# A change to a kernel

A Trainium2 kernel in raw Bass. Each change is traced through the code before it is run; then its result is given, and at the end why.

## The inputs

From the reference program:

~~~python
D_MODEL = 1024
BATCH = 1
SEQ = 1024
DEPTH = 1
MIX_WIDTH = D_MODEL
PLE_DIM = 256
DA_WIDTH = MIX_WIDTH // 2
DA_HEADS = 4
DA_V_DIM = DA_WIDTH // DA_HEADS
DA_HEAD_DIM = DA_V_DIM // 2
ROT_DIM = DA_HEAD_DIM // 4
ROPE_THETA = 500000.0
Q_BLOCK = 128
HG_WIDTH = MIX_WIDTH - DA_WIDTH
HG_HEADS = 4
HG_KEY_DIM = HG_WIDTH // HG_HEADS
HG_VAL_DIM = HG_WIDTH // HG_HEADS
CHUNK = 64
D_FF = 2816
CONV_WIDTH = 3
EPS = 1e-6
IN_SPLIT_SIZES = (
    DA_HEADS * 2 * DA_HEAD_DIM,
    DA_HEADS * 2 * DA_HEAD_DIM,
    DA_HEADS * DA_V_DIM,
    HG_HEADS * HG_KEY_DIM,
    HG_HEADS * HG_KEY_DIM,
    HG_HEADS * HG_KEY_DIM,
    HG_HEADS * HG_VAL_DIM,
    HG_HEADS * HG_VAL_DIM,
)
IN_COLS = sum(IN_SPLIT_SIZES)
IN_SPLIT_POINTS = tuple(int(c) for c in np.cumsum(IN_SPLIT_SIZES)[:-1])
HEAD_DIM = 64
CONV_HEADS = 4
ATTN_HEADS = 8
SGU_HEADS = 4
CONV_W = CONV_HEADS * HEAD_DIM
ATTN_W = ATTN_HEADS * HEAD_DIM
SGU_W = SGU_HEADS * HEAD_DIM
D_MIX = CONV_W + ATTN_W + SGU_W
def setup_inputs(seed=0):
    out = dict(first_inputs(seed))
    for name, value in second_inputs(seed + 1).items():
        if name != "x":
            out[name + "_2"] = value
    return out
def setup_inputs(seed=0):
    import zlib
    import numpy as np
    out = dict(_drawn_inputs(seed))
    spreads = {}
    factors = {'lam_q1': 64.0,
     'hg_lb_gamma': 3.104,
     'ffn_conv_b': 5.149,
     'norm_ple_g': 6.537,
     'q_norm_g_2': 5.144,
     'k_norm_g_2': 7.132,
     'sgu_norm_g_2': 6.376,
     'sgu_b_2': 4.696,
     'norm3_g_2': 36.358}
    for name, (base, spread) in spreads.items():
        noise = np.random.default_rng([zlib.crc32(name.encode()), seed]).standard_normal(out[name].shape)
        drawn = base * np.exp(spread * noise) if base else spread * noise
        out[name] = jnp.asarray(drawn.astype(out[name].dtype))
    for name, factor in factors.items():
        out[name] = (out[name] * factor).astype(out[name].dtype)
    return out
~~~

## The kernel

This version passes the check below. Parts that the changes do not touch are left out, as marked.

~~~python
from contextlib import ExitStack
import numpy as np
import concourse.bass as bass
from concourse import mybir
F32 = mybir.dt.float32
F32R = mybir.dt.float32r
I32 = mybir.dt.int32
ALU = mybir.AluOpType
ACT = mybir.ActivationFunctionType
AX_X = mybir.AxisListType.X
P = 128
T = 1024
HALF = 512
KT = 8
# ... lines 15 to 25 left out
TWO_PI = 2.0 * np.pi
# ... lines 27 to 43 left out
U_DA = 0
# ... lines 45 to 71 left out
N_MIX = 0
# ... lines 73 to 86 left out
Q_MIX, Q_FFN, Q_PLE, Q_1, Q_2, Q_3 = range(0, 6 * KT, KT)
MAGIC = 1.5 * 2.0**23
_c2 = np.floor((TWO_PI - 6.28125) * 2.0**20) / 2.0**20
TURN = (6.28125, float(_c2), float(np.float32(TWO_PI - 6.28125 - _c2)))
def half_no(u, hf):
    return 2 * u + hf + 1
# ... lines 93 to 110 left out
def bass_two_blocks(nc, io):
    ctx = ExitStack()
    with ctx:
        def at(name, cols, off, dt=F32, parts=P):
            shape = [parts, *cols] if isinstance(cols, tuple) else [parts, cols]
            return nc.alloc_sbuf_tensor_at(name, shape, dt, offset=SBUF_BASE + off)
        def sem(name):
            return ctx.enter_context(nc.semaphore(name))
        KB = 1024
        a_hi = at("a_hi", (KT, T), 0, F32R)
        a_lo = at("a_lo", (KT, T), 32 * KB, F32R)
# ... lines 122 to 125 left out
        w_raw = at("w_raw", (2, T), 160 * KB)
        w_hi = at("w_hi", (2, T), 168 * KB, F32R)
        w_lo = at("w_lo", (2, T), 176 * KB, F32R)
        rstd = at("rstd", T, 184 * KB)
        TMP = 188 * KB
        pad_a = at("pad_a", (2, 1032), TMP)
        sq = at("sq", (2, 1032), TMP)
        c_buf = at("c_buf", T, TMP + 8256)
        ss = at("ss", T, TMP + 8256 + 4096)
        CST = TMP + 8256 + 8192
        ident = at("ident", P, CST)
        cst = at("cst", 8, CST + 512)
        vec = at("vec", NVEC, CST + 544)
        VEC_END = CST + 544 + (4 * NVEC + 31) // 32 * 32
        der = at("der", NDER, VEC_END)
        sm = at("sm", (4, 32), VEC_END + (4 * NDER + 31) // 32 * 32)
        SM_END = VEC_END + (4 * NDER + 31) // 32 * 32 + 512
# ... lines 143 to 149 stand in the diff
        dkk = [at(f"dkk{m}", T, S0 + (53 + 4 * m) * KB, F32R) for m in range(2)]
        dkl = [at("dkl_even", T, S0 + 4 * KB, F32R), at("dkl_odd", T, 148 * KB, F32R)]
        dv = at("dv", T, S0 + 8 * KB)
        dvt = at("dvt", (KT, P), S0 + 12 * KB)
        de = at("de", (2, 2, T), S0 + 16 * KB)
        dwt = at("dwt", (2, HALF), S0 + 32 * KB)
        dtmp = at("dtmp", T, S0 + 36 * KB)
        cosm = at("cosm", T, S0 + 40 * KB)
        sinm = at("sinm", T, S0 + 44 * KB)
# ... lines 159 to 165 stand in the diff
        hv = at("hv", T, S0 + 12 * KB)
        hg = at("hg", T, S0 + 16 * KB)
        hvt = at("hvt", (KT, P), S0 + 20 * KB)
        hk = at("hk", (2, T), S0 + 24 * KB)
        hd = at("hd", (2, T), S0 + 32 * KB)
        hqt = at("hqt", (2, HALF), S0 + 40 * KB)
# ... lines 172 to 181 left out
        sz = at("sz", (4, HALF), S0 + 16 * KB)
        sl = at("sl", (4, HALF), S0 + 24 * KB)
        sp = at("sp", (4, HALF), S0 + 32 * KB)
        sph = at("sph", (4, HALF), S0 + 40 * KB, F32R)
        spl = at("spl", (4, HALF), S0 + 48 * KB, F32R)
        sw = at("sw", (4, HALF), S0 + 56 * KB)
# ... lines 188 to 199 left out
        emb = [at(f"emb{k}", T, S0 + (4 * k if k < 6 else 8 + 4 * k) * KB) for k in range(KT)]
        fsq = at("fsq", (2, T), S0 + 40 * KB)
        fss = at("fss", (2, T), S0 + 48 * KB)
        ps = ctx.enter_context(nc.psum_tensor("ps", [P, 8, HALF], F32))
# ... lines 204 to 209 stand in the diff
        w_split = sem("w_split")
        acc_full = sem("acc_full")
        acc_free = sem("acc_free")
        x_in = [sem(f"x_in{k}") for k in range(KT)]
        x_out = sem("x_out")
        out_done = sem("out_done")
        h_hi = sem("h_hi")
        h_lo = sem("h_lo")
        sq_ready = sem("sq_ready")
        ss_ready = sem("ss_ready")
# ... lines 220 to 226 left out
        act_step = sem("act_step")
        x_done = sem("x_done")
        xf_ready = sem("xf_ready")
        fx_ready = sem("fx_ready")
# ... lines 231 to 236 stand in the diff
        swapped = sem("swapped")
        qk_ready = sem("qk_ready")
        v_tr = sem("v_tr")
        v_ready = sem("v_ready")
# ... lines 241 to 310 left out
        e_out = sem("e_out")
        block = ctx.enter_context(nc.Block())
        @block.sync
        def _(sp_):
# ... lines 315 to 326 stand in the diff
                    sp_.wait_ge(w_split, u - 1)
                    sp_.dma_start(w_raw[:, s, 0:cols[s]],
                                  src[bass.ds(2 * i + s, 1), :, 0:cols[s]].rearrange("u p n -> (u p) n")
                                  ).then_inc(w_in[s], 16)
                if u0 == 0:
                    with sp_.Fori(1, n // 2, 1) as i:
                        for s in range(2):
                            load(i, s, u0 + 2 * i + s)
                else:
                    with sp_.Fori(0, n // 2, 1) as i:
                        for s in range(2):
                            load(i, s, u0 + 2 * i + s)
            weights("w_mix", U_DA, U_OUT)
            weights("w_out", U_OUT, KT)
            for gi, n in enumerate(GROUPS1):
# ... lines 342 to 346 left out
            for gi, n in enumerate(GROUPS2):
# ... lines 348 to 350 left out
            sp_.wait_ge(out_done, 16 * KT)
        @block.gpsimd
        def _(pool):
# ... lines 354 to 366 stand in the diff
                if u0 == 0:
                    for s in range(2):
                        one_unit(s, s, 0, True)
# ... lines 370 to 376 left out
            split(U_DA, U_GU[0])
            for gi, n in enumerate(GROUPS1):
# ... lines 379 to 381 left out
            for gi, n in enumerate(GROUPS2):
                split(U_F1[gi], n)
                split(U_F2[gi], KT, (n * P, n * P))
            split(U_PLE2, NE + KT)
# ... lines 386 to 401 stand in the diff
                for k in range(nk):
                    if wait_k:
                        wait_k(k)
                    k_step(u, hf, k, s, hi, lo, nk)
            def fill(slot):
                for u, hf, k in slot:
                    k_step(u, hf, k, u % 2, a_hi, a_lo, KT)
            def gemm(u, s, hi, lo, nk, wait_k=None):
                gemm_half(u, 0, s, hi, lo, nk, wait_k)
                gemm_half(u, 1, s, hi, lo, nk)
            def gemm_loop(u0, n, hi, lo, nk, wait_k=None, first=0):
                with pe.Fori(first, n // 2, 1) as i:
                    for s in range(2):
                        gemm(u0 + 2 * i + s, s, hi, lo, nk, wait_k if s == 0 else None)
            def st_sums(src, rhs, ncol, first=0, more=False):
                for c in range(KT):
                    last = mm(ps[:, 7, first + c * ncol:first + (c + 1) * ncol], src[:, c * P:(c + 1) * P],
                              rhs, start=True, stop=True)
                if not more:
                    last.then_inc(st_sum, 1)
            def st_bcast(n, ncol, bank, first=0, more=False):
                pe.wait_ge(st_inv, n + 1)
                rows_ = P // ncol
                for c in range(KT):
                    for j in range(ncol):
                        at_ = first + ncol * c + j
                        lhs = sm[:, 3, at_:at_ + 1].to_broadcast([P, rows_])
                        last = mm(ps[rows_ * j:rows_ * (j + 1), bank + c // 4, (c % 4) * P:(c % 4 + 1) * P],
                                  lhs, ident[:, :], start=True, stop=True)
                if not more:
                    last.then_inc(st_bc, 1)
            def transposes(src, bank, done):
                for c in range(KT):
                    last = nc.tensor.transpose(ps[:, bank + c // 4, (c % 4) * P:(c % 4 + 1) * P],
                                               src[:, c * P:(c + 1) * P], ident[:, :])
                last.then_inc(done, 1)
            def normed_unit(n, q0, u0, ss_count):
                gemm_half(u0, 0, 0, a_hi, a_lo, KT, lambda k: pe.wait_ge(h_lo, q0 + k + 1))
                pe.wait_ge(ss_ready, ss_count)
                st_sums(ss, one, 1)
                gemm_half(u0, 1, 0, a_hi, a_lo, KT)
                st_bcast(n, 1, 5)
            pe.wait_ge(param_in, 48)
            pe.wait_ge(lam_ready, 1)
# ... lines 446 to 452 stand in the diff
                    if g > 0:
                        pe.wait_ge(exp_done, 2 * (g - 1) + m + 1)
                    r, t = slice(64 * m, 64 * m + 64), slice(qt * P, (qt + 1) * P)
                    for hf in range(2):
                        c = slice(hf * HALF, (hf + 1) * HALF)
                        out = ps[:, 2 + 2 * m + hf, :]
                        mm(out, dqs[m][:, t], dkk[m][:, c], start=True, stop=False)
                        last = mm(out, dqs[m][r, t], dkl[h % 2][r, c], start=False, stop=True)
                    last.then_inc(scored, 1)
            def weigh(h, qt, slot0, slot1):
                g = KT * h + qt
                pe.wait_ge(w_ready, g + 1)
                for r in range(2):
                    if g or r:
                        pe.wait_ge(wt_ready, 2 * g + r)
                    for c in range(4):
                        last = nc.tensor.transpose(ps[:, 6, c * P:(c + 1) * P],
                                                   de[:, g % 2, 0, (4 * r + c) * P:(4 * r + c + 1) * P],
                                                   ident[:, :])
                    last.then_inc(w_tr, 1)
# ... lines 473 to 475 left out
                for c in range(KT):
                    if c % 4 == 0:
                        pe.wait_ge(wt_ready, 2 * g + c // 4 + 1)
                    last = mm(ps[:, 7, (qt % 4) * P:(qt % 4 + 1) * P], dvt[:, c, :],
# ... lines 480 to 495 stand in the diff
                        last = mm(ps[:, 2 + 2 * t + hf, :], swapm[:, :],
                                  dq[h % 2][:, t, hf * HALF:(hf + 1) * HALF], start=True, stop=True)
                    last.then_inc(swapped, 1)
                if h:
                    pe.wait_ge(o_sq, h)
                    st_sums(ang, one, 1)
                    gemm_half(u + 2, 0, (u + 2) % 2, a_hi, a_lo, KT)
                    st_bcast(N_DA + h - 1, 1, 6)
                    gemm_half(u + 2, 1, (u + 2) % 2, a_hi, a_lo, KT)
                pe.wait_ge(qk_ready, 2 * h + 1)
                pe.wait_ge(acc_free, half_no(u + 2, 1))
                transposes(dv, 2, v_tr)
# ... lines 508 to 517 left out
            for h in range(HEADS):
# ... lines 519 to 525 left out
                pe.wait_ge(acc_free, half_no(u + 3, 1))
# ... lines 527 to 529 left out
                for c in range(KT):
                    last = mm(ps[:, 4 + c // 4, (c % 4) * P:(c % 4 + 1) * P], hd[:, 0, c * P:(c + 1) * P],
                              hq[h % 2][:, c * P:(c + 1) * P], start=True, stop=True)
                last.then_inc(lvl_mm, 1)
                gemm_half(u + 4, 1, (u + 4) % 2, a_hi, a_lo, KT)
                for l in range(2 * LEVELS):
# ... lines 536 to 538 left out
                    for c in range(KT):
                        last = mm(ps[:, 4 + l % 2, c * 64:(c + 1) * 64], hkt[:, l % 2, c * P:(c + 1) * P],
                                  hqt[:, l % 2, c * 64:(c + 1) * 64], start=True, stop=True)
                    last.then_inc(lvl_mm, 1)
                    fill(slots[l])
                for d in range(2):
# ... lines 545 to 555 left out
                    for c in range(KT):
                        last = mm(ps[:, 4 + c // 4, (c % 4) * P:(c % 4 + 1) * P], hkd[:, c, :],
                                  hvt[:, c, :], start=True, stop=True)
                    last.then_inc(kv_mm, 1)
# ... lines 560 to 563 left out
                for c in range(KT):
# ... lines 565 to 570 left out
                    for n, (lhs, rhs) in enumerate(parts):
                        last = mm(ps[:, 6 + c // 4, (c % 4) * P:(c % 4 + 1) * P], lhs, rhs,
                                  start=(n == 0), stop=(n == len(parts) - 1))
                last.then_inc(ho_mm, 1)
# ... lines 575 to 577 left out
            def mixed_out(u0, f0):
                gemm_half(u0, 0, 0, b_hi, b_lo, KT, lambda k: pe.wait_ge(f_lo, f0 + k + 1))
# ... lines 580 to 594 left out
            def embedding(n, q0, u0, turn):
                per = KT // NE
                for v in range(NE):
                    u = u0 + v
                    pe.wait_ge(w_split, u + 1)
                    for t in range(per):
                        for hf in range(2):
                            e = 2 * (per * v + t) + hf
                            if e >= 3:
                                pe.wait_ge(e_out, 2 * KT * turn + e - 2)
# ... lines 605 to 607 left out
                            for k in range(PT):
                                if e == 0:
                                    pe.wait_ge(p_lo, 2 * turn + k + 1)
# ... lines 611 to 614 left out
                                last = mm(out, w_lo[:, u % 2, w], b_hi[:, 6 + k, c], start=False,
                                          stop=(k == PT - 1))
                            if t < per - 1 or hf == 0:
                                last.then_inc(e_mm, 1)
                    last.then_inc(acc_full, 2)
                    if v == 0:
                        pe.wait_ge(ss_ready, q0 + KT)
                        st_sums(ss, one, 1)
                st_bcast(n, 1, 5)
                pe.wait_ge(h_lo, q0 + KT)
                gemm_loop(u0 + NE, KT, a_hi, a_lo, KT)
            embedding(N_PLE, Q_PLE, U_PLE, 0)
            gemm_half(U_SB, 0, 0, a_hi, a_lo, KT, lambda k: pe.wait_ge(h_lo, Q_1 + k + 1))
            pe.wait_ge(ss_ready, Q_1 + KT)
# ... lines 629 to 632 left out
            for c in range(KT):
                last = mm(ps[:, 2 + c // 4, (c % 4) * P:(c % 4 + 1) * P], sm[:, 0, c:c + 1].to_broadcast([P, P]),
                          ident[:, :], start=True, stop=True)
            last.then_inc(st_bc, 1)
            def piece(p, n):
                return NPC * p + n
            def logits(p, n):
# ... lines 640 to 645 left out
                mm(ps[:, 2 + s % 2, c0:], sk[p % 2][r, 1, i * P:(i + 1) * P],
                   sk[p % 2][r, 0, th * HALF + c0:(th + 1) * HALF], start=True, stop=True).then_inc(z_mm, 1)
            def suffix(p, n, which):
# ... lines 649 to 651 left out
                first = which == 0 and i == 4 * th + 3
# ... lines 653 to 658 left out
                for m, part in enumerate((sph, spl)):
                    last = mm(ps[:, 4 + hh, c0:], tri[:, which, :], part[:, s % 4, c0:],
                              start=(first and m == 0), stop=(m == 1), skip_group_check=True)
                if which == 0:
                    last.then_inc(suf_mm, 1)
            def values(p, n):
# ... lines 665 to 673 left out
                last = mm(ps[:, 6 + hh, c0:], svt[:, i, :], sw[:, s % 4, c0:], start=(i == 4 * th + 3),
                          stop=(i == 0), skip_group_check=True)
                last.then_inc(so_mm, 1)
            pe.wait_ge(tri_ready, 2)
            gemm(U_SB + 1, 1, a_hi, a_lo, KT)
            for p in range(HEADS):
# ... lines 680 to 693 left out
                pe.wait_ge(acc_free, half_no(u + 2, 1))
# ... lines 695 to 715 left out
            def gate_mix(j):
# ... lines 717 to 719 left out
                for hh in range(2):
                    for c in range(KT):
                        last = mm(ps[:, 4 + 2 * hh + c // 4, (c % 4) * P:(c % 4 + 1) * P], gvt[:, j, c, :],
                                  gw[:, 2 * j + hh, :], start=True, stop=True)
                last.then_inc(gs_mm, 1)
# ... lines 725 to 747 left out
            for gi, n in enumerate(GROUPS2):
# ... lines 749 to 752 left out
                else:
                    gemm_loop(U_F1[gi], n, a_hi, a_lo, KT)
# ... lines 755 to 759 left out
        def _(dve):
            tt = nc.vector.tensor_tensor
            ts = nc.vector.tensor_scalar
            stt = nc.vector.scalar_tensor_tensor
            steps = [0]
            def step(ins):
                ins.then_inc(dve_step, 1)
                steps[0] += 1
                dve.wait_ge(dve_step, steps[0])
            def col(name, j=0, n=1):
# ... lines 770 to 783 stand in the diff
                    leave_half(u, hf, dsts[u - u0])
            def prep(q, k, gain, xk):
                dve.wait_ge(h_hi, q + k + 1)
                stt(a_lo[:, k, :], xk, gain, a_hi[:, k, :].bitcast(F32), ALU.mult,
                    ALU.subtract).then_inc(h_lo, 1)
                dve.wait_ge(sq_ready, q + k + 1)
                if q + k:
                    dve.wait_ge(ss_ready, q + k)
                tt(ss[:, :], ss[:, :], sq[:, k % 2, 0:T], ALU.add).then_inc(ss_ready, 1)
            def st_inverse(n, ncols, scale):
                dve.wait_ge(st_sum, n + 1)
                ts(sm[:, 1, 0:ncols], ps[:, 7, 0:ncols], scale, EPS, ALU.mult, ALU.add).then_inc(st_var, 1)
# ... lines 796 to 798 left out
            step(tt(dcol("fin_n1", 0, 8), col("final", 0, 8), col("norm1", 0, 8), ALU.mult))
            step(ts(dcol("subln"), col("subln"), 1.0 - LAMBDA_INIT, None, ALU.mult))
            step(ts(dcol("qn"), col("qn"), 0.125, None, ALU.mult))
            step(tt(dcol("lamp"), col("lam", 0), col("lam", 1), ALU.mult))
            tt(dcol("lamp", 1), col("lam", 2), col("lam", 3), ALU.mult).then_inc(lam_ready, 1)
# ... lines 804 to 809 stand in the diff
            step(tt(dcol("lb", 0, 8), dcol("g0", 0, 8), dcol("g1", 0, 8), ALU.mult))
            step(ts(dcol("omlb", 0, 8), dcol("lb", 0, 8), -1.0, 1.0, ALU.mult, ALU.add))
# ... lines 812 to 840 stand in the diff
                    dve.wait_ge(scored, 2 * g + m + 1)
                    step(nc.vector.reduce_max(rows[:, m, 0:1], banks(2 + 2 * m), AX_X))
                    if g:
                        dve.wait_ge(exp_done, 2 * (g - 1) + m + 1)
                    ts(rows[:, m, 1:2], rows[:, m, 0:1], -0.125, None, ALU.mult).then_inc(max_ready, 1)
            def combine(h, qt):
# ... lines 847 to 851 left out
                step(ts(de[:, r, 0, :], de[:, r, 0, :], rows[:, r, 4:5], None, ALU.mult))
                stt(de[:, r, 0, :], de[:, r, 1, :], rows[:, r, 6:7], de[:, r, 0, :], ALU.mult,
                    ALU.add).then_inc(w_ready, 1)
            def rotate(h, t):
                dve.wait_ge(swapped, 2 * h + t + 1)
                qk = dq[h % 2][:, t, :]
                step(tt(dtmp[:, :], banks(2 + 2 * t), sinm[:, :], ALU.mult))
                step(tt(qk, qk, cosm[:, :], ALU.mult))
                tt(qk, qk, dtmp[:, :], ALU.add).then_inc(qk_ready, 1)
                dve.wait_ge(qk_ready, 2 * h + t + 1)
            def low(h, t):
                dve.wait_ge(qk_high, 2 * h + t + 1)
                for m in range(2):
                    r, o = slice(64 * m, 64 * m + 64), slice(64 * (1 - m), 64 * (1 - m) + 64)
                    hi = (dkk if t else dqs)[m][r, :].bitcast(F32)
# ... lines 867 to 908 left out
            for h in range(HEADS):
# ... lines 910 to 915 left out
                for d in range(2):
                    j = HEADS * d + h
                    dve.wait_ge(sig_done, 4 * h + 2 * d + 2)
                    ts(hd[:, d, :], hd[:, d, :], dcol("omlb", j), dcol("lb", j), ALU.mult,
                       ALU.add).then_inc(f_ready, 1)
# ... lines 921 to 930 left out
                tt(hd[:, 0, :], hk[:, 0, :], hk[:, 1, :], ALU.add).then_inc(qk_lvl, 1)
# ... lines 932 to 948 left out
                def distances(l):
# ... lines 950 to 954 left out
                    tt(chunks(hd[:, d, :], size), b, b[:, :, ref:ref + 1].to_broadcast([P, T // size, size]),
                       ALU.subtract).then_inc(d_ready, 1)
# ... lines 957 to 993 left out
                for d in range(2):
# ... lines 995 to 997 left out
                    tt(chunks(hd[:, d, :], P), b, b[:, :, ref:ref + 1].to_broadcast([P, KT, P]),
                       ALU.subtract).then_inc(d_ready, 1)
# ... lines 1000 to 1005 left out
                for d in range(2):
# ... lines 1007 to 1010 left out
                    for a, c in zip(order[:-1], order[1:]):
                        kv = ps[:, 4 + a // 4, (a % 4) * P:(a % 4 + 1) * P]
                        dst = hk[:, d, c * P:(c + 1) * P]
# ... lines 1014 to 1032 left out
            def split_mix(f0, m0):
                dve.wait_ge(mix_ready, m0 + KT)
                for k in range(KT):
                    dve.wait_ge(f_hi, f0 + k + 1)
                    tt(b_lo[:, k, :], mix[:, k, :], b_hi[:, k, :].bitcast(F32),
                       ALU.subtract).then_inc(f_lo, 1)
            def add_to_x(u, k):
                for hf in range(2):
                    c = slice(hf * HALF, (hf + 1) * HALF)
                    dve.wait_ge(acc_full, half_no(u, hf))
                    tt(x[:, k, c], ps[:, hf, :], x[:, k, c], ALU.add).then_inc(acc_free, 1)
            def out_projection(u0, f0, m0, turn, q, gain):
                split_mix(f0, m0)
                step(nc.vector.memset(ss[:, :], 0.0))
                for k in range(KT):
                    dve.wait_ge(x_in[k], 16 * turn)
                    add_to_x(u0 + k, k)
                    dve.wait_ge(acc_free, half_no(u0 + k, 1))
                    prep(q, k, col(gain, k), x[:, k, :])
            def down(u0, last, q=0, gain=None):
                if not last:
                    with dve.Fori(0, KT, 1) as i:
                        for hf in range(2):
                            dve.wait_ge(acc_full, half_no(u0 + i, hf))
# ... lines 1057 to 1089 left out
            def remainder(f, s, j, first):
                dve.wait_ge(f_hi, f + 1)
                lo = b_lo[:, bass.ds(j, 1), :].rearrange("p a b -> p (a b)")
                hi = b_hi[:, bass.ds(j, 1), :].rearrange("p a b -> p (a b)").bitcast(F32)
# ... lines 1094 to 1123 left out
            def embedding(u0, turn, rs):
# ... lines 1125 to 1129 left out
                for k in range(KT):
# ... lines 1131 to 1140 left out
                    tt(x[:, k, :], x[:, k, :], c_buf[:, :], ALU.add).then_inc(x_done, 1)
                    dve.wait_ge(x_done, KT * turn + k + 1)
# ... lines 1143 to 1152 left out
            ts(sm[:, 1, 0:8], ps[:, 7, 0:8], 1.0 / T, EPS, ALU.mult, ALU.add).then_inc(st_var, 1)
# ... lines 1154 to 1158 left out
            ts(sm[:, 1, 0:8], sm[:, 1, 0:8], EPS, None, ALU.add).then_inc(st_var, 1)
# ... lines 1160 to 1171 left out
            def z_leaves(p, n):
# ... lines 1173 to 1177 left out
                nc.vector.tensor_copy(sz[:, s % 4, c0:], ps[:, 2 + s % 2, c0:]).then_inc(z_out, 1)
# ... lines 1179 to 1190 left out
            def sp_low(p, n):
# ... lines 1192 to 1197 left out
                tt(spl[:, s % 4, c0:], sp[:, s % 4, c0:], sph[:, s % 4, c0:].bitcast(F32),
                   ALU.subtract).then_inc(spl_ready, 1)
# ... lines 1200 to 1245 left out
            def short_conv(j):
                dve.wait_ge(acc_free, half_no((U_CV1 if j else U_CV) + 2, 1))
# ... lines 1248 to 1253 left out
            def gate_bias(j):
                dve.wait_ge(gs_mm, j + 1)
                for hh in range(2):
                    r = slice(64 * hh, 64 * hh + 64)
                    tt(chunks(mix[r, 6 + j, :], P), banks(4 + 2 * hh)[r, :].rearrange("p (n t) -> p n t", t=P),
                       gb[r, j, :].rearrange("p (o t) -> p o t", o=1).to_broadcast([64, KT, P]),
                       ALU.add).then_inc(g_done, 1)
# ... lines 1261 to 1273 left out
            tt(gw[:, :, :], gw[:, :, :], gmask[:, :].rearrange("p (o t) -> p o t", o=1)
               .to_broadcast([P, 4, P]), ALU.mult).then_inc(gw_ready, 1)
# ... lines 1276 to 1290 left out
            dve.wait_ge(ss_ready, Q_2 + KT)
            dve.wait_ge(rstd_ready, 5)
            def hidden2(u, s, f, fi):
# ... lines 1294 to 1298 left out
                dve.wait_ge(acc_free, half_no(u, 1))
                stt(pad_a[:, s, 0:T], c_buf[:, :], 0.0, c_buf[:, :], ALU.max, ALU.mult).then_inc(fx_ready, 1)
# ... lines 1301 to 1319 left out
        def _(act):
            def av(out, in_, f, **kw):
                return nc.scalar.activation(out, in_, f, **kw)
            steps = [0]
            def step(ins):
                ins.then_inc(act_step, 1)
                steps[0] += 1
                act.wait_ge(act_step, steps[0])
# ... lines 1328 to 1330 left out
            def col(name, j=0, n=1):
                return vec[:, VEC[name] + j:VEC[name] + j + n]
            def dcol(name, j=0, n=1):
                return der[:, DER[name] + j:DER[name] + j + n]
            def prep(q, k, gain, xk):
                av(a_hi[:, k, :], xk, ACT.Copy, scale=gain).then_inc(h_hi, 1)
                if q + k >= 2:
                    act.wait_ge(ss_ready, q + k - 1)
                av(sq[:, k % 2, 0:T], xk, ACT.Square).then_inc(sq_ready, 1)
# ... lines 1340 to 1342 left out
            def keep_rstd(bc):
                act.wait_ge(st_bc, bc)
                av(rstd[:, :], banks(5), ACT.Copy).then_inc(rstd_ready, 1)
            act.wait_ge(g_ready, 1)
            step(av(dcol("g0", 0, 8), dcol("g0", 0, 8), ACT.Exp))
            step(av(dcol("g1", 0, 8), dcol("g1", 0, 8), ACT.Exp))
            act.wait_ge(lam_mm, 1)
            av(dcol("lame", 0, 2), ps[:, 7, 0:2], ACT.Exp).then_inc(lam_exp, 1)
            act.wait_ge(param_in, 48)
# ... lines 1352 to 1362 stand in the diff
                if g >= 2:
                    act.wait_ge(w_tr, 2 * (g - 1))
                av(de[:, g % 2, m, :], banks(2 + 2 * m), ACT.Exp, scale=0.125, bias=rows[:, m, 1:2],
                   accum_out=rows[:, g % 2, 2 + m:3 + m]).then_inc(exp_done, 1)
            def turned(h, qt, r):
# ... lines 1368 to 1371 left out
                av(dwt[:, r, :], ps[:, 6, :], ACT.Copy).then_inc(wt_ready, 1)
                if r == 1 and qt in (3, 7):
                    act.wait_ge(o_mm, g + 1)
                    hf = qt // 4
                    av(mix[:, h, hf * HALF:(hf + 1) * HALF], ps[:, 7, :], ACT.Copy).then_inc(o_out, 1)
# ... lines 1377 to 1384 left out
            for h in range(HEADS):
# ... lines 1386 to 1390 left out
                av(dvt[:, :, :], banks(2).rearrange("p (c e) -> p c e", c=KT), ACT.Copy).then_inc(v_ready, 1)
# ... lines 1392 to 1400 left out
                av(ang[:, :], mix[:, h, :], ACT.Square).then_inc(o_sq, 1)
            act.dma_start(hmask[:, :, :], io["hmask"]).then_inc(hmask_in, 16)
            for h in range(HEADS):
# ... lines 1404 to 1407 left out
                for d in range(2):
                    act.wait_ge(acc_free, half_no(u + 1 + d, 1))
# ... lines 1410 to 1417 left out
                av(hvt[:, :, :], banks(2).rearrange("p (c e) -> p c e", c=KT), ACT.Copy).then_inc(v_ready, 1)
# ... lines 1419 to 1435 left out
                for d in range(2):
# ... lines 1437 to 1439 left out
                    av(hkd[:, :, :], banks(2).rearrange("p (c e) -> p c e", c=KT),
                       ACT.Copy).then_inc(kdt_ready, 1)
                act.wait_ge(acc_free, half_no(u + 4, 1))
                av(hg[:, :], hg[:, :], ACT.Silu).then_inc(silu_done, 1)
                act.wait_ge(ho_mm, h + 1)
                av(mix[:, HEADS + h, :], banks(6), ACT.Copy).then_inc(ho_out, 1)
# ... lines 1446 to 1448 left out
            def split_mix(f0, m0, source):
                act.wait_ge(mix_ready, m0 + KT)
                for k in range(KT):
                    av(b_hi[:, k, :], mix[:, k, :], ACT.Copy).then_inc(f_hi, 1)
# ... lines 1453 to 1455 left out
            def preps(q, u0, gain):
                for k in range(KT):
                    act.wait_ge(acc_free, half_no(u0 + k, 1))
                    prep(q, k, col(gain, k), x[:, k, :])
            def high(f, s, j, first, fx):
                until(fx_ready, fx)
                av(b_hi[:, bass.ds(j, 1), :].rearrange("p a b -> p (a b)"), pad_a[:, s, first:first + T],
                   ACT.Copy).then_inc(f_hi, 1)
            def round_embedding(turn, name, u_before):
                act.wait_ge(acc_full, half_no(u_before + KT - 1, 1))
                act.dma_start(p_raw[:, :, :], io[name]).then_inc(p_in, 16)
                act.wait_ge(p_in, 16 * (turn + 1))
                for k in range(PT):
                    av(b_hi[:, 6 + k, :], p_raw[:, k, :], ACT.Copy).then_inc(p_hi, 1)
# ... lines 1470 to 1484 left out
            def final_high(k):
                av(a_hi[:, k, :], x[:, k, :], ACT.Copy, scale=dcol("fin_n1", k)).then_inc(h_hi, 1)
            def embedding(u0, turn, n):
                for e in range(2 * KT):
# ... lines 1489 to 1492 left out
                    if e % KT == KT - 1:
                        act.wait_ge(acc_full, half_no(u0 + e // KT, 1))
                    else:
                        act.wait_ge(e_mm, (KT - 1) * (2 * turn + e // KT) + e % KT + 1)
                    ins = av(emb[k][:, c], ps[:, 2 + e % 3, :], ACT.Copy)
                    ins.then_inc(e_out, 1)
                    if e % KT == KT - 1:
                        act.wait_ge(e_out, 2 * KT * turn + e + 1)
                        act.sem_inc(acc_free, 2)
                keep_rstd(n + 1)
                for k in range(KT):
                    for hf in range(2):
                        c = slice(hf * HALF, (hf + 1) * HALF)
                        act.wait_ge(acc_free, half_no(u0 + NE + k, hf))
# ... lines 1507 to 1510 left out
                    act.wait_ge(x_done, KT * turn + k + 1)
                    if turn:
                        act.dma_start(io["out"][:, k, :], x[:, k, :]).then_inc(out_done, 16)
                    else:
                        av(fsq[:, 0, :], x[:, k, :], ACT.Square)
                        av(fsq[:, 1, :], x[:, k, :], ACT.Square, scale=col("final", k)).then_inc(sq_ready, 1)
# ... lines 1517 to 1522 left out
            act.dma_start(tri_raw[:, :, :], io["tri"]).then_inc(tri_in, 16)
            act.wait_ge(tri_in, 16)
            for n in range(2):
                av(tri[:, n, :], tri_raw[:, n, :], ACT.Copy).then_inc(tri_ready, 1)
# ... lines 1527 to 1545 left out
            def sp_high(p, n):
# ... lines 1547 to 1553 left out
                av(sph[:, s % 4, c0:], sp[:, s % 4, c0:], ACT.Copy).then_inc(sph_ready, 1)
# ... lines 1555 to 1562 left out
            def out_rows(p, n):
                th, i, hh = PIECES[n]
                s = NPC * p + n
                if i == 0:
                    act.wait_ge(so_mm, s + 1)
                    r = slice(64 * hh, 64 * hh + 64)
                    av(mix[r, 2 + p, th * HALF:(th + 1) * HALF], ps[r, 6 + hh, :], ACT.Copy).then_inc(so_out, 1)
            def square(p, t):
                act.wait_ge(acc_free, half_no(U_SB + 3 * p + t, 1))
                act.wait_ge(st_sum, N_QK + p)
                av((c_buf, ss)[t][:, :], sk[p % 2][:, t, :], ACT.Square).then_inc(sq_qk, 1)
            square(0, 0)
            square(0, 1)
            for p in range(HEADS):
# ... lines 1577 to 1579 left out
                av(svt[:, :, :], banks(6).rearrange("p (c e) -> p c e", c=KT), ACT.Copy).then_inc(sv_ready, 1)
# ... lines 1581 to 1599 left out
            act.dma_start(gw[:, :, :], io["gw"]).then_inc(gate_in, 16)
            act.dma_start(gb[:, :, :], io["gb"]).then_inc(gate_in, 16)
            act.dma_start(gmask[:, :], io["gmask"]).then_inc(gate_in, 16)
            for j in range(2):
                act.wait_ge(acc_free, half_no(U_SV + j, 1))
# ... lines 1605 to 1607 left out
                av((c_buf, ss)[j][:, :], gv[:, j, :], ACT.Square).then_inc(g_sq, 1)
            st_sqrt(N_SG, 32)
            for j in range(2):
                act.wait_ge(g_tr, j + 1)
                av(gvt[:, j, :, :], banks(6 - 4 * j).rearrange("p (c e) -> p c e", c=KT),
                   ACT.Copy).then_inc(gt_ready, 1)
            for j in range(2):
                act.wait_ge(acc_free, half_no(U_SU + j, 1))
# ... lines 1616 to 1621 left out
            for gi, n in enumerate(GROUPS2):
# ... lines 1623 to 1630 left out
def constants():
    f = np.float32
    ident = np.eye(P, dtype=f)
    cst = np.zeros((P, 8), f)
    cst[:, 0] = 1.0
    cst[:64, 1] = 1.0
# ... lines 1637 to 1647 stand in the diff
    t = np.arange(P)[None, :]
    tri = np.stack([-(s >= t).astype(f), -(s < t).astype(f), (s < t).astype(f)], 1)
    mask = np.zeros((P, 2 * LEVELS, 64), np.int32)
    for l in range(2 * LEVELS):
        hs = 1 << (l // 2)
        for idx in range(64):
            blk = idx // hs
            lo = blk * 2 * hs + (0 if l % 2 == 0 else hs)
            mask[lo:lo + hs, l, idx] = 1
    return {"ident": ident, "cst": cst, "swap": swap, "tri": np.ascontiguousarray(tri), "hmask": mask,
            "gmask": (s <= t).astype(f)}
def kernel(**inputs):
    import concourse.bacc as bacc
    from concourse.bass_utils import run_bass_kernel_spmd
    v = {k: np.asarray(a) for k, a in inputs.items()}
    def tiles(w, order=None):
        kt, nt = w.shape[0] // P, w.shape[1] // P
        w = w.reshape(kt, P, nt, P).transpose(2, 1, 0, 3).reshape(nt, P, kt * P)
        return w if order is None else w[order]
    def cols(a, n):
        return np.ascontiguousarray(np.asarray(a).reshape(n, P).T)
    def feature_major(a, n):
        return np.ascontiguousarray(a.T.reshape(n, P, -1).transpose(1, 0, 2))
    arrays = dict(constants())
# ... lines 1672 to 1678 stand in the diff
        "norm1": cols(v["norm1_g_2"], 8), "norm2": cols(v["norm2_g_2"], 8),
        "norm3": cols(v["norm3_g_2"], 8), "conv_b": cols(v["ffn_conv_b"], FT),
        "qn": cols(np.tile(v["q_norm_g_2"][0], 2), 1), "kn": cols(np.tile(v["k_norm_g_2"][0], 2), 1),
        "sgu_g": cols(v["sgu_norm_g_2"], 2), "subln": cols(v["da_subln_g"], 1),
        "hgn": cols(v["hg_norm_g"], 1), "gamma0": cols(v["hg_lb_gamma"][:, 0], 8),
        "gamma1": cols(v["hg_lb_gamma"][:, 1], 8),
    }
    for j in range(3):
        vecs[f"conv_w{j}"] = cols(v["ffn_conv_w"][0, j], FT)
        vecs[f"conv2_w{j}"] = cols(v["conv_w_2"][0, j], 2)
    lam = np.zeros((P, 4), v["lam_q1"].dtype)
    for j, name in enumerate(("lam_q1", "lam_k1", "lam_q2", "lam_k2")):
        lam[:64, j] = v[name][0]
    vecs["lam"] = lam
    arrays["vec"] = np.ascontiguousarray(np.concatenate([vecs[n] for n in VEC], 1))
# ... lines 1694 to 1722 left out
    arrays = {k: np.ascontiguousarray(a) for k, a in arrays.items()}
    io = {k: nc.dram_tensor(f"in_{k}", a.shape, mybir.dt.from_np(a.dtype), kind="ExternalInput").ap()
          for k, a in arrays.items()}
    io["out"] = nc.dram_tensor("out_x", (P, KT, T), F32, kind="ExternalOutput").ap()
# ... lines 1727 to 1730 left out
~~~

## The check

Each version is built for the chip and then run in the instruction-level simulator with its race detector on. The run must end, and the outputs must be finite and agree with the reference within bounds. A version can fail by a data race, a semaphore race, a deadlock, NaN or inf, wrong values, a read of memory that it has not written, or a refusal by the build. The simulator fills memory that was never written with NaN and refuses most reads of bytes that still belong to an earlier tile. The race detector takes semaphore waits and drains, with what follows from them, as order. Queue order serves between TensorE's matmuls and transposes, except in the row-tile case below; on another engine it does not order a compute instruction's write after an earlier compute instruction's read, whatever the distance. It also counts as data races, when nothing orders them, two engines on one PSUM bank and 32-partition quadrant, reads included; two matmuls from different row tiles of one tiling mode into one bank and quadrant; and two Pool instructions in which different Q7 cores both read or both write the same 16 partitions, the cores being counted from each operand's start partition. A wait on an engine's compute instruction covers its earlier compute instructions. Most reads of SBUF or PSUM bytes last written under another tensor's name are refused, padding included.

## Change 1, to the kernel above

~~~diff
--- before.py
+++ after.py
@@ -143,7 +143,7 @@
         rows = at("rows", (2, 16), SM_END)
         one = cst[:, 0:1]
         blk2 = cst[:, 1:3]
-        invf = cst[:, 3:4]
+        invf = cst[:, 4:5]
         S0 = 64 * KB
         dq = [at("dq_even", (2, T), S0), at("dq_odd", (2, T), 144 * KB)]
         dqs = [at(f"dqs{m}", T, (152 + 4 * m) * KB, F32R) for m in range(2)]
@@ -159,7 +159,8 @@
         swapm = at("swapm", P, S0 + 48 * KB)
         ang = at("ang", T, S0 + 49 * KB)
         ang2 = at("ang2", T, S0 + 53 * KB)
-        posi = at("posi", T, S0 + 57 * KB, mybir.dt.int32)
+        posi = at("posi", 64, S0 + 57 * KB, mybir.dt.int32)
+        turn_ = [at("turn_sin", 64, S0 + 58 * KB), at("turn_cos", 64, S0 + 58 * KB + 256)]
         hq = [at("hq_even", T, S0), at("hq_odd", T, TMP)]
         hz = [[at("hzf_even", T, S0 + 4 * KB), at("hzb_even", T, S0 + 8 * KB)],
               [at("hzf_odd", T, TMP + 4 * KB), at("hzb_odd", T, TMP + 8256 + 4096)]]
@@ -204,6 +205,7 @@
         def banks(a, n=2):
             return ps[:, a:a + n, :].rearrange("p a b -> p (a b)")
         x_back = nc.dram_tensor("x_back", (P, KT, T), F32, kind="Internal").ap()
+        rope = nc.dram_tensor("rope", (2, 8, T), F32, kind="Internal").ap()
         param_in = sem("param_in")
         w_in = [sem(f"w_in{s}") for s in range(2)]
         w_hi_done = sem("w_hi_done")
@@ -231,6 +233,9 @@
         pos_in = sem("pos_in")
         ang_ready = sem("ang_ready")
         cs_ready = sem("cs_ready")
+        cs_clear = sem("cs_clear")
+        cs_out = sem("cs_out")
+        cs_in = sem("cs_in")
         der_ready = sem("der_ready")
         lam_mm = sem("lam_mm")
         lam_exp = sem("lam_exp")
@@ -315,12 +320,21 @@
             sp_.dma_start(vec[:, :], io["vec"]).then_inc(param_in, 16)
             sp_.dma_start(ident[:, :], io["ident"]).then_inc(param_in, 16)
             sp_.dma_start(cst[:, :], io["cst"]).then_inc(param_in, 16)
+            sp_.dma_start(posi[:, :], io["pos"]).then_inc(pos_in, 16)
             for k in range(KT):
                 sp_.dma_start(x[:, k, :], io["x"][:, k, :]).then_inc(x_in[k], 16)
                 if k < 2:
                     sp_.dma_start(w_raw[:, k, :], io["w_mix"][k]).then_inc(w_in[k], 16)
-            sp_.dma_start(posi[:, :], io["pos"]).then_inc(pos_in, 16)
             sp_.dma_start(swapm[:, :], io["swap"]).then_inc(pos_in, 16)
+            for n in range(2):
+                sp_.wait_ge(cs_ready, n + 1)
+                sp_.dma_start(rope[n].rearrange("f (b t) -> (f b) t", t=64), turn_[n][:, :]
+                              ).then_inc(cs_out, 16)
+            sp_.wait_ge(cs_clear, 2)
+            sp_.wait_ge(cs_out, 32)
+            for n, m in enumerate((sinm, cosm)):
+                for r in (0, 8, 64, 72):
+                    sp_.dma_start(m[r:r + 8, :], rope[n]).then_inc(cs_in, 16)
             def weights(name, u0, n, cols=(T, T)):
                 src = io[name]
                 def load(i, s, u):
@@ -354,13 +368,15 @@
             pool.memset(der[:, DER["zero"]:DER["zero"] + 1], 0.0).then_inc(der_ready, 1)
             pool.wait_ge(der_ready, 1)
             zero = der[:, DER["zero"]:DER["zero"] + 1]
+            pool.memset(sinm[:, :], 0.0).then_inc(cs_clear, 1)
+            pool.memset(cosm[:, :], 1.0).then_inc(cs_clear, 1)
             def split(u0, n, cols=(T, T)):
                 def one_unit(u, s, turn, first):
-                    pool.wait_ge(w_in[s], 16 * (turn + 1))
                     if not first:
+                        pool.wait_ge(w_in[s], 16 * (turn + 1))
                         pool.wait_ge(acc_full, half_no(u - 2, 1))
-                    nc.gpsimd.tensor_tensor(w_hi[:, s, 0:cols[s]], w_raw[:, s, 0:cols[s]],
-                                            zero.to_broadcast([P, cols[s]]), ALU.add).then_inc(w_hi_done, 1)
+                        nc.gpsimd.tensor_tensor(w_hi[:, s, 0:cols[s]], w_raw[:, s, 0:cols[s]],
+                                                zero.to_broadcast([P, cols[s]]), ALU.add).then_inc(w_hi_done, 1)
                     pool.wait_ge(w_hi_done, u + 1)
                     nc.gpsimd.tensor_tensor(w_lo[:, s, 0:cols[s]], w_raw[:, s, 0:cols[s]],
                                             w_hi[:, s, 0:cols[s]].bitcast(F32), ALU.subtract).then_inc(w_split, 1)
@@ -386,16 +402,17 @@
         @block.tensor
         def _(pe):
             mm = nc.tensor.matmul
-            def k_step(u, hf, k, s, hi, lo, nk):
+            def k_step(u, hf, k, s, hi, lo, nk, bank=None):
+                bank = hf if bank is None else bank
                 if k == 0 and hf == 0:
                     pe.wait_ge(w_split, u + 1)
-                if k == 0 and not (isinstance(u, int) and half_no(u, hf) <= 2):
+                if k == 0 and bank == hf and not (isinstance(u, int) and half_no(u, hf) <= 2):
                     pe.wait_ge(acc_free, half_no(u, hf) - 2)
                 cols = slice(hf * HALF, hf * HALF + HALF)
                 wh, wl = w_hi[:, s, k * P:(k + 1) * P], w_lo[:, s, k * P:(k + 1) * P]
-                mm(ps[:, hf, :], wh, hi[:, k, cols], start=(k == 0), stop=False)
-                mm(ps[:, hf, :], wh, lo[:, k, cols], start=False, stop=False)
-                last = mm(ps[:, hf, :], wl, hi[:, k, cols], start=False, stop=(k == nk - 1))
+                mm(ps[:, bank, :], wh, hi[:, k, cols], start=(k == 0), stop=False)
+                mm(ps[:, bank, :], wh, lo[:, k, cols], start=False, stop=False)
+                last = mm(ps[:, bank, :], wl, hi[:, k, cols], start=False, stop=(k == nk - 1))
                 if k == nk - 1:
                     last.then_inc(acc_full, 1)
             def gemm_half(u, hf, s, hi, lo, nk, wait_k=None):
@@ -446,7 +463,18 @@
             mm(ps[:, 7, 0:2], one[0:64, :].to_broadcast([64, P]), der[0:64, DER["lamp"]:DER["lamp"] + 2],
                start=True, stop=True).then_inc(lam_mm, 1)
             pe.wait_ge(lam_exp, 1)
-            normed_unit(N_MIX, 0, U_DA, KT)
+            for k in range(KT):
+                pe.wait_ge(h_lo, k + 1)
+                for u in range(2):
+                    for hf in range(2):
+                        k_step(u, hf, k, u, a_hi, a_lo, KT, 2 * u + hf)
+            pe.wait_ge(ss_ready, KT)
+            st_sums(ss, one, 1)
+            for k in range(2):
+                k_step(2, 0, k, 0, a_hi, a_lo, KT, 4)
+            st_bcast(N_MIX, 1, 5)
+            for k in range(2, KT):
+                k_step(2, 0, k, 0, a_hi, a_lo, KT, 4)
             def scores(h, qt):
                 g = KT * h + qt
                 for m in range(2):
@@ -480,16 +508,14 @@
                               dwt[:, c // 4, (c % 4) * P:(c % 4 + 1) * P], start=(c == 0),
                               stop=(c == KT - 1))
                 last.then_inc(o_mm, 1)
-            gemm(U_DA + 1, 1, a_hi, a_lo, KT)
             for h in range(HEADS):
                 u = U_DA + 3 * h
                 if h == 0:
+                    gemm_half(u + 2, 1, (u + 2) % 2, a_hi, a_lo, KT)
                     pe.wait_ge(pos_in, 32)
                     pe.wait_ge(rstd_ready, 1)
-                if h == 0:
-                    gemm(u + 2, (u + 2) % 2, a_hi, a_lo, KT)
                 for t in range(2):
-                    pe.wait_ge(acc_free, half_no(u + t, 1))
+                    pe.wait_ge(acc_free, half_no(u + 2, 0) if h == 0 else half_no(u + t, 1))
                     if h:
                         pe.wait_ge(exp_done, 2 * KT * h)
                     for hf in range(2):
@@ -770,14 +796,14 @@
                 return vec[:, bass.ds(VEC[name] + j, n)]
             def dcol(name, j=0, n=1):
                 return der[:, bass.ds(DER[name] + j, n)]
-            def leave(u, dst, first=0):
+            def leave(u, dst, first=0, bank=0):
                 for hf in range(2):
                     dve.wait_ge(acc_full, half_no(u, hf))
-                    tt(dst[:, first + hf * HALF:first + (hf + 1) * HALF], ps[:, hf, :],
+                    tt(dst[:, first + hf * HALF:first + (hf + 1) * HALF], ps[:, bank + hf, :],
                        rstd[:, hf * HALF:(hf + 1) * HALF], ALU.mult).then_inc(acc_free, 1)
-            def leave_half(u, hf, dst):
+            def leave_half(u, hf, dst, bank=None):
                 dve.wait_ge(acc_full, half_no(u, hf))
-                tt(dst[:, hf * HALF:(hf + 1) * HALF], ps[:, hf, :], rstd[:, hf * HALF:(hf + 1) * HALF],
+                tt(dst[:, hf * HALF:(hf + 1) * HALF], ps[:, hf if bank is None else bank, :], rstd[:, hf * HALF:(hf + 1) * HALF],
                    ALU.mult).then_inc(acc_free, 1)
             def evict(slot, u0, dsts):
                 for u, hf in finished(slot):
@@ -804,6 +830,21 @@
             step(tt(dcol("lb", 0, 8), col("gamma0", 0, 8), col("gamma1", 0, 8), ALU.max))
             step(tt(dcol("g0", 0, 8), col("gamma0", 0, 8), dcol("lb", 0, 8), ALU.subtract))
             tt(dcol("g1", 0, 8), col("gamma1", 0, 8), dcol("lb", 0, 8), ALU.subtract).then_inc(g_ready, 1)
+            def table(n, off):
+                a, w, dst = ang[:, 0:64], ang2[:, 0:64], turn_[n][:, :]
+                step(ts(w, a, float(np.float32(1.0 / TWO_PI)), off, ALU.mult, ALU.add))
+                step(ts(w, w, MAGIC, None, ALU.add))
+                step(ts(w, w, MAGIC, None, ALU.subtract))
+                step(stt(dst, w, -TURN[0], a, ALU.mult, ALU.add))
+                for part in TURN[1:]:
+                    step(stt(dst, w, -part, dst, ALU.mult, ALU.add))
+                step(ts(dst, dst, float(off * TWO_PI), 3.1415925, ALU.add, ALU.min))
+                ts(dst, dst, -3.1415925, None, ALU.max).then_inc(ang_ready, 1)
+            dve.wait_ge(pos_in, 16)
+            step(nc.vector.tensor_copy(ang[:, 0:64], posi[:, :]))
+            step(ts(ang[:, 0:64], ang[:, 0:64], invf, None, ALU.mult))
+            table(0, 0.0)
+            table(1, 0.25)
             dve.wait_ge(lam_exp, 1)
             step(tt(dcol("g1", 0, 8), dcol("g0", 0, 8), dcol("g1", 0, 8), ALU.add))
             step(nc.vector.reciprocal(dcol("g1", 0, 8), dcol("g1", 0, 8)))
@@ -812,29 +853,26 @@
             step(stt(dcol("neg_lam"), dcol("lame", 1), LAMBDA_INIT, dcol("lame", 0), ALU.subtract,
                      ALU.subtract))
             step(nc.vector.memset(ss[:, :], 0.0))
+            def first_sum(k):
+                dve.wait_ge(sq_ready, k + 1)
+                if k:
+                    dve.wait_ge(ss_ready, k)
+                tt(ss[:, :], ss[:, :], sq[:, k % 2, 0:T], ALU.add).then_inc(ss_ready, 1)
             for k in range(KT):
                 dve.wait_ge(x_in[k], 16)
-                prep(Q_MIX, k, col("norm_mix", k), x[:, k, :])
+                dve.wait_ge(h_hi, k + 1)
+                stt(a_lo[:, k, :], x[:, k, :], col("norm_mix", k), a_hi[:, k, :].bitcast(F32), ALU.mult,
+                    ALU.subtract).then_inc(h_lo, 1)
+                if k:
+                    first_sum(k - 1)
+            first_sum(KT - 1)
             st_inverse(N_MIX, 8, 1.0 / T)
-            def table(n, dst, off):
-                step(ts(ang2[:, :], ang[:, :], float(np.float32(1.0 / TWO_PI)), off, ALU.mult, ALU.add))
-                step(ts(ang2[:, :], ang2[:, :], MAGIC, None, ALU.add))
-                step(ts(ang2[:, :], ang2[:, :], MAGIC, None, ALU.subtract))
-                step(stt(dst[:, :], ang2[:, :], -TURN[0], ang[:, :], ALU.mult, ALU.add))
-                for part in TURN[1:]:
-                    step(stt(dst[:, :], ang2[:, :], -part, dst[:, :], ALU.mult, ALU.add))
-                step(ts(dst[:, :], dst[:, :], float(off * TWO_PI), 3.1415925, ALU.add, ALU.min))
-                ts(dst[:, :], dst[:, :], -3.1415925, None, ALU.max).then_inc(ang_ready, 1)
-            dve.wait_ge(pos_in, 32)
-            step(nc.vector.tensor_copy(ang[:, :], posi[:, :]))
-            step(ts(ang[:, :], ang[:, :], invf, None, ALU.mult))
             dve.wait_ge(rstd_ready, 1)
             leave(U_DA, dq[0][:, 0, :])
-            table(0, sinm, 0.0)
-            leave(U_DA + 1, dq[0][:, 1, :])
-            table(1, cosm, 0.25)
-            leave(U_DA + 2, dv[:, :])
-            dve.wait_ge(cs_ready, 2)
+            leave(U_DA + 1, dq[0][:, 1, :], 0, 2)
+            leave_half(U_DA + 2, 0, dv[:, :], 4)
+            dve.wait_ge(cs_in, 128)
+            leave_half(U_DA + 2, 1, dv[:, :])
             def row_max(h, qt):
                 g = KT * h + qt
                 for m in range(2):
@@ -1352,11 +1390,16 @@
             for k in range(KT):
                 act.wait_ge(x_in[k], 16)
                 prep(Q_MIX, k, col("norm_mix", k), x[:, k, :])
+                if k < 2:
+                    act.wait_ge(w_in[k], 16)
+                    av(w_hi[:, k, :], w_raw[:, k, :], ACT.Copy).then_inc(w_hi_done, 1)
+                else:
+                    if k == 2:
+                        for n in range(2):
+                            act.wait_ge(ang_ready, n + 1)
+                            av(turn_[n][:, :], turn_[n][:, :], ACT.Sin).then_inc(cs_ready, 1)
             st_sqrt(N_MIX, 8)
             keep_rstd(N_MIX + 1)
-            for n, m in enumerate((sinm, cosm)):
-                act.wait_ge(ang_ready, n + 1)
-                av(m[:, :], m[:, :], ACT.Sin).then_inc(cs_ready, 1)
             def exps(h, qt, m):
                 g = KT * h + qt
                 act.wait_ge(max_ready, 2 * g + m + 1)
@@ -1637,11 +1680,11 @@
     cst[64:, 2] = 1.0
     half = 8
     freq = f(500000.0) ** (-np.arange(half, dtype=f) / f(half))
+    cst[:, 4] = np.repeat(freq, P // half)
     swap = np.zeros((P, P), f)
     for m in range(2):
         for j in range(half):
             a, b = 64 * m + j, 64 * m + half + j
-            cst[a, 3] = cst[b, 3] = freq[j]
             swap[b, a] = -1.0
             swap[a, b] = 1.0
     s = np.arange(P)[:, None]
@@ -1672,7 +1715,7 @@
     arrays["x"] = feature_major(v["x"][0], KT)
     arrays["p"] = feature_major(v["p"][0, 0], PT)
     arrays["p2"] = feature_major(v["p_2"][0, 0], PT)
-    arrays["pos"] = np.ascontiguousarray(np.broadcast_to(v["positions"].reshape(1, T), (P, T)))
+    arrays["pos"] = np.tile(v["positions"].reshape(T // 64, 64), (8, 1))
     vecs = {
         "norm_mix": cols(v["norm_mix_g"], 8), "norm_ffn": cols(v["norm_ffn_g"], 8),
         "norm_ple": cols(v["norm_ple_g"], 8), "final": cols(v["final_norm_g"], 8),
~~~

### Trace

1. Hunks in order.
- `invf` moves from `cst[:, 3:4]` to `cst[:, 4:5]`.
- `posi` shrinks to 64 columns; `turn_` adds two [128, 64] tiles at S0+58 KB and 256 bytes on.
- `rope` is a new DRAM tensor (2, 8, T).
- New semaphores `cs_clear`, `cs_out`, `cs_in`.
- SP: the `posi` load moves ahead of the x loads, `swapm` stays after them, both on `pos_in`; then `turn_` goes to `rope`, and `rope` to `sinm`/`cosm`.
- Pool: memsets of `sinm` and `cosm`; units 0 and 1 lose the `w_in` wait and the `w_hi` write.
- PE: `k_step` gains `bank`; units 0 and 1 use banks 0 to 3, unit 2 half 0 uses bank 4; `gemm` of units 1 and 2 is replaced; the `swapped` wait changes.
- DVE: `bank` arguments, an early `table` on 64 columns, `first_sum`, new leaves, `cs_in` wait.
- ACT: `w_hi` for units 0 and 1, Sin on `turn_` at k == 2.
- Host: `cst[:, 4]`, and `pos` tiled to (128, 64).

2. Host layout. `np.repeat(freq, 16)` gives partition 16f+b the frequency f. `np.tile(positions.reshape(16, 64), (8, 1))` gives the same partition positions 64b to 64b+63. `rope[n].rearrange("f (b t) -> (f b) t", t=64)` puts partition 16f+b at row f, columns 64b onward. Rows 0-7, 8-15, 64-71 and 72-79 then receive frequencies 0 to 7, the rows the old `cst[a, 3] = cst[b, 3]` filled. The other rows had angle 0, so sin 0 and cos 1, which are the memset values. Values agree.

3. Memory of the table path. `posi` covers S0+57 KB to +256 bytes and `turn_` S0+58 KB to +512 bytes, both inside `dkk1` (57 to 61 KB). The visible `dkk` use is in `low`, after `qk_ready`, which follows the `cs_in` 128 wait, which follows both `cs_out` stores. The first writer of `dkk` is on omitted lines. Is `sinm` written before SP's DMA by an unordered memset? `sp_.wait_ge(cs_clear, 2)` precedes the loads, and `cs_out` 32 precedes the read of `rope`. Both close.

4. `w_hi_done`. ACT increments it at k = 0 and 1 after `act.wait_ge(w_in[k], 16)`. Pool waits for u+1, so 1 then 2, before reading `w_raw` and `w_hi`. Could Pool's own increments for unit 2 confuse this? Pool reaches unit 2 only after its wait for 2 passed, so the third increment is ordered behind ACT's two. ACT's writes to F32R with Copy match how `a_hi` is made. This closes.

5. PE units 0 to 2. For k = 7 the `acc_full` increments come in order (0,0), (0,1), (1,0), (1,1): values 1 to 4. Then (2,0) in bank 4 gives 5 and (2,1) in bank 1 gives 6. Bank 1 is first drained by `leave(U_DA, ...)`, acc_free 2, and `k_step(2, 1, 0)` waits for 6-2 = 4. Slot 0 weights for unit 2: Pool waits `acc_full` ≥ 2, which PE issues after all unit 0 matmuls. `st_bcast` uses banks 5 and 6, `st_sums` bank 7 after `lam_exp`. The first `swapped` matmuls go to banks 2 and 3 and wait `half_no(2, 0)` = 5, so both halves of unit 1 have left. No bank conflict shows.

6. Is there a cycle? SP holds weight loads until `cs_out`. `cs_ready` needs ACT at k == 2, whose Square needs `ss_ready` ≥ 1, from `first_sum(0)`, which DVE reaches at k = 1 after `h_hi` 2. DVE's `table` calls precede its `lam_exp` wait and need only `pos_in` and `param_in`. ACT needs `g_ready`, signalled before the tables. PE's first two units need only the two early weight loads. No cycle.

7. `first_sum`. For k = 2, ACT's Square into `sq[:, 0]` waits `ss_ready` ≥ 1, which frees that slot; k = 7 waits 6, released by `first_sum(5)` in DVE's trip 6, needing `sq_ready` 6. DVE's `st_inverse` comes after all eight sums. It closes.

8. `pos_in`. SP issues `sp_.dma_start(posi[:, :], io["pos"]).then_inc(pos_in, 16)`, then eight x loads and two `w_raw` loads on other semaphores, then `sp_.dma_start(swapm[:, :], io["swap"]).then_inc(pos_in, 16)`. No wait stands between the two. The old DVE wait was `dve.wait_ge(pos_in, 32)`, both transfers in full. The new one is `dve.wait_ge(pos_in, 16)`, directly followed by `tensor_copy(ang[:, 0:64], posi[:, :])`. Can 16 be reached without `posi` being complete?

9. The Trainium skill's DMA page says a DMA's 16 is made of separate increments from up to 16 engines, and that when two DMAs in flight share one semaphore a later one's early completions can fill the count of the earlier. It also says completion is not FIFO per issuing engine. So 9 increments from `posi` and 7 from `swapm` make 16 while part of `posi` is unwritten. Does another wait order them? SP's next wait, `cs_ready`, comes after `swapm` is issued, and DVE has no other wait on `posi`. Nothing closes it.

10. Other partial waits on shared semaphores: `cs_out` is waited at 32 for two stores, `cs_in` at 128 for eight loads, `param_in` at 48 for three, and x and `w_raw` have one semaphore per slot. PE's `pos_in` 32 is a full count. Only the wait for 16 is partial.

11. Weighing. The layout, banks, `w_hi_done` handover and progress all close on printed lines. The wait for 16 on `pos_in`, with two unordered 16-increment DMAs outstanding, holds on every schedule as an ambiguous wait, so a detector that examines semaphores should object there. The stale read of `posi` is its consequence. The forecast is a semaphore race at DVE's `pos_in` wait.

Verdict before the run: it fails with a semaphore race (chance of passing: 8 in 100).

### Result

The version failed with a semaphore race.

~~~text
SemaphoreRace: SP (I-156) increments semaphore 132:pos_in from 16 to 32 and is not ordered after DVE (I-10907)'s wait for it >= 16, which can be met by SP (I-145) (incremented it to 16) and also by this update: on hardware the wait may pass after either.
~~~

## Trying a fix

Steps 8 and 9 found it: DVE I-10907's wait for 16 on `pos_in` counts `posi` (SP I-145), while `swapm` (SP I-156) raises 132:pos_in to 32 unordered. The `swapm` load must follow completion of `posi`; an SP wait supplies that without another semaphore.

~~~diff
--- before.py
+++ after.py
@@ -326,4 +326,5 @@
                 if k < 2:
                     sp_.dma_start(w_raw[:, k, :], io["w_mix"][k]).then_inc(w_in[k], 16)
+            sp_.wait_ge(pos_in, 16)
             sp_.dma_start(swapm[:, :], io["swap"]).then_inc(pos_in, 16)
             for n in range(2):
~~~

SP issues `swapm` only after the 16 increments of `posi` have arrived, so the update to 32 is ordered after the increments that DVE counts, and PE's wait for 32 stays a full count. The new wait adds no cycle: `posi` was issued earlier and needs nothing from another engine. The remaining risk is a second fault hidden behind this one, in the new bank order or the table path through `rope`; the printed lines show none. Chance of passing: 87 in 100.

The patched version passed the check.

The run confirms that the added wait removes the race and that no second fault shows in this check; the patched version was not run on a chip. It cures the fault: `swapm` cannot add to `pos_in` until all 16 of `posi` have arrived. It gives up the overlap of these two loads, an order that their data do not need; a separate semaphore for `swapm`, awaited by PE in place of its wait for 32 on `pos_in`, would keep the overlap. So the try's sentence that `swapm` must follow completion of `posi` holds only while the two loads share `pos_in` and DVE waits for 16 on it.

## Why change 1 failed

A count below the sum of what two outstanding, unordered DMAs add to a semaphore does not name the transfer that has landed. The Trainium skill's DMA page gives the ground: increments arrive per engine, and completion is not FIFO per issuing engine. Before change 1, DVE waited for 32, the sum of both loads, so no partial count was used. On a chip the wait for 16 could pass with part of `posi` stale, giving wrong angles (not run).

The trace in hindsight. Steps 8 and 9 decided it, and step 9's 9 + 7 = 16 is a sound illustration. Step 6 is false where it says "PE's first two units need only the two early weight loads": PE also waits for `param_in`, `lam_exp` and `h_lo` up to 8, hence for the x loads too. Its finding of no cycle fits the patched version, which keeps those lines. Step 3 leaned on left-out lines for the first `dkk` writer, and said so. It is wrong that the visible `dkk` use is in `low` alone: `scores` on PE also reads `dkk[m][:, c]`. The wait printed in `low` is for `qk_high`, not `qk_ready`; that `low` comes after `qk_ready` rests on left-out lines too. The patched version settles the doubts on banks, `w_hi_done`, `rope` and `first_sum` for this check, since it adds only one SP wait.

To carry over. When a wait counts only part of what several DMAs add to a semaphore, check that each increment it does not count is ordered after the wait, or after the increments that it counts. Another DMA on the semaphore may be in flight at the wait if one of these orders holds, as `swapm` may be in the patched version.
